# A change to a kernel

A Trainium2 kernel in raw Bass for eight cores. Each change is traced through the code before it is run; then its result is given, and at the end why.

## The inputs

From the reference program:

~~~python
D_MODEL = 2048
BATCH = 32
SEQ = 256
DEPTH = 1
DEC_BATCH = 8
DEC_SEQ = 1024
GRID_W = 64
D_MIX = D_MODEL
D_CHUNK = D_MIX // 2
D_SSM = D_MIX - D_CHUNK
CHUNK = 128
CHUNK_HEADS = 8
CHUNK_HEAD_DIM = D_CHUNK // CHUNK_HEADS
SSM_GROUP = 16
N_SSM_GROUPS = D_SSM // SSM_GROUP
SSM_STATE = 64
D_IN = 2 * D_CHUNK + D_SSM
D_FF = 4 * D_MODEL
N_MOD = 6
EPS = 1e-6
DT_MIN = 1e-3
DT_MAX = 1e-1
def setup_inputs(seed: int = 0) -> dict:
    key = jax.random.key(seed)
    ks = jax.random.split(key, 32)
    f32 = jnp.float32
    nrm = lambda k, shape, s: jax.random.normal(k, shape, f32) * s
    gain = lambda k, shape: 1.0 + 0.02 * jax.random.normal(k, shape, f32)
    lam_im_base = math.pi * jnp.arange(SSM_STATE, dtype=f32)
    return {
        "x_prompt": nrm(ks[0], (BATCH, SEQ, D_MODEL), 1.0),
        "x_sample": nrm(ks[1], (DEC_BATCH, DEC_SEQ, D_MODEL), 1.0),
        "state_ssm": nrm(ks[2], (DEC_BATCH, DEPTH, 2, 2, N_SSM_GROUPS, SSM_STATE), 0.3),
        "c": nrm(ks[3], (DEC_BATCH, D_MODEL), 1.0),
        "c_ctx": nrm(ks[4], (D_MODEL,), 1.0),
        "w_ada": nrm(ks[5], (DEPTH, D_MODEL, N_MOD * D_MODEL), 0.5 * D_MODEL ** -0.5),
        "b_ada": nrm(ks[6], (DEPTH, N_MOD * D_MODEL), 0.02),
        "g_pre_mix": gain(ks[7], (DEPTH, D_MODEL)),
        "w_in": nrm(ks[8], (DEPTH, D_MODEL, D_IN), D_MODEL ** -0.5),
        "chunk_w_s": nrm(ks[9], (DEPTH, CHUNK_HEADS, CHUNK, CHUNK), CHUNK ** -0.5),
        "chunk_b_s": gain(ks[10], (DEPTH, CHUNK_HEADS, CHUNK)),
        "chunk_g_v": gain(ks[11], (DEPTH, D_CHUNK)),
        "ssm_lam_re": -0.5 + 0.01 * jax.random.normal(ks[12], (DEPTH, 2, N_SSM_GROUPS, SSM_STATE), f32),
        "ssm_lam_im": lam_im_base + 0.01 * jax.random.normal(ks[13], (DEPTH, 2, N_SSM_GROUPS, SSM_STATE), f32),
        "ssm_log_dt": jax.random.uniform(ks[14], (DEPTH, 2, N_SSM_GROUPS), f32, math.log(DT_MIN), math.log(DT_MAX)),
        "ssm_b_re": nrm(ks[15], (DEPTH, 2, N_SSM_GROUPS, SSM_STATE, SSM_GROUP), (2 * SSM_GROUP) ** -0.5),
        "ssm_b_im": nrm(ks[16], (DEPTH, 2, N_SSM_GROUPS, SSM_STATE, SSM_GROUP), (2 * SSM_GROUP) ** -0.5),
        "ssm_c_re": nrm(ks[17], (DEPTH, 2, N_SSM_GROUPS, SSM_GROUP, SSM_STATE), 2.0 ** -0.5),
        "ssm_c_im": nrm(ks[18], (DEPTH, 2, N_SSM_GROUPS, SSM_GROUP, SSM_STATE), 2.0 ** -0.5),
        "ssm_d": nrm(ks[19], (DEPTH, D_SSM), 0.5),
        "w_glu": nrm(ks[20], (DEPTH, D_SSM, D_SSM), D_SSM ** -0.5),
        "b_glu": nrm(ks[21], (DEPTH, D_SSM), 0.02),
        "g_out_a": gain(ks[22], (DEPTH, D_CHUNK)),
        "g_out_b": gain(ks[23], (DEPTH, D_SSM)),
        "w_out": nrm(ks[24], (DEPTH, D_MIX, D_MODEL), D_MIX ** -0.5),
        "g_post_mix": gain(ks[25], (DEPTH, D_MODEL)),
        "g_pre_ffn": gain(ks[26], (DEPTH, D_MODEL)),
        "w_ff1": nrm(ks[27], (DEPTH, D_MODEL, D_FF), D_MODEL ** -0.5),
        "w_ff2": nrm(ks[28], (DEPTH, D_FF, D_MODEL), D_FF ** -0.5),
        "g_post_ffn": gain(ks[29], (DEPTH, D_MODEL)),
    }
~~~

## The kernel

This version passes the check below. Parts that the changes do not touch are left out, as marked.

~~~python
import contextlib
import math
import numpy as np
import concourse.bass as bass
import concourse.mybir as mybir
from concourse.bass_utils import run_bass_kernel_spmd
F32 = mybir.dt.float32
BF16 = mybir.dt.bfloat16
I32 = mybir.dt.int32
AF = mybir.ActivationFunctionType
ALU = mybir.AluOpType
AX = mybir.AxisListType
# ... lines 13 to 15 left out
ENGINES = ("pe", "act", "dve", "pool", "sp")
class Count:
    def __init__(self, sem, known, step=1):
        self.sem, self.known, self.step, self.n, self.at = sem, known, step, 0, {}
    def inc(self, inst, name=None):
        self.n += self.step
        inst.then_inc(self.sem, self.step)
        if name is not None:
            self.at[name] = self.n
# ... lines 25 to 32 left out
def build():
# ... lines 34 to 63 left out
    rec1_d = scratch("rec1", [32, 128, 772])
# ... lines 65 to 72 left out
    def words(a, n):
        return SB[:, a:a + n]
    A_HT, A_W, A_V, A_RING, A_WORK, A_MISC = 0, 16384, 24576, 32768, 36864, 50816
    taken = {}
    def carve(base, n):
        o = taken.get(base, 0)
        taken[base] = o + n
        return words(base + o, n)
# ... lines 81 to 94 left out
    BNS = words(A_MISC + taken[A_MISC], 192).rearrange("p (t a b) -> p t a b", t=8, a=4)
# ... lines 96 to 104 left out
    HT = [words(A_HT + u * 8192, 8192).bitcast(BF16).rearrange("p (k n) -> p k n", k=16) for u in range(2)]
    WV = [words(A_W + j * 4096, 4096).bitcast(BF16).rearrange("p (k n) -> p k n", k=16) for j in range(2)]
    VH = words(A_V, 8192).bitcast(BF16).rearrange("p (u h n) -> p u h n", u=2, h=8)
    RINGV = [words(A_RING + i * 1024, 1024).bitcast(BF16).rearrange("p (k n) -> p k n", k=16) for i in range(4)]
    XS = [words((A_W if i < 4 else A_V) + (i % 4) * 2048, 2048) for i in range(8)]
# ... lines 110 to 114 left out
    RINGA = [words(A_RING + i * 1024, 1024) for i in range(4)] + [words(A_W + taken[A_W] - 1024, 1024)]
# ... lines 116 to 134 left out
    YG = [words(A_HT + u * 8192, 8192).rearrange("p (o n) -> p o n", o=8) for u in range(2)]
    YGB = [words(A_W + u * 4096, 4096).bitcast(BF16).rearrange("p (o n) -> p o n", o=8) for u in range(2)]
    WG = words(A_RING, 4096).bitcast(BF16).rearrange("p (k n) -> p k n", k=8)
# ... lines 138 to 146 left out
    WO = [words(a, 4096).bitcast(BF16).rearrange("p (k n) -> p k n", k=16)
          for a in (A_WORK, A_WORK + 4096, A_HT, A_HT + 4096)]
    MO = [words((A_HT if t < 4 else A_WORK) + (t % 4) * 2048, 2048) for t in range(8)]
    A_H1 = A_HT + 8192
    ATV = [words(A_H1, 2048).bitcast(BF16), words(A_H1 + 2048, 2048).bitcast(BF16)]
    AT = [x.rearrange("p (c n) -> p c n", c=4) for x in ATV]
    RT = [words(A_H1 + 4096 + i * 512, 512) for i in range(4)]
    GF = words(A_H1 + 6144, 2048)
    RING2 = [words(A_RING + i * 2048, 2048) for i in range(2)]
    FFP = [words(A_TAIL + i * 2048, 2048).bitcast(BF16) for i in range(3)]
# ... lines 157 to 181 left out
    for (kind, n), need, last in wanted:
# ... lines 183 to 186 left out
        held_by[k], free_at[k] = len(psrc) - 1, last
# ... lines 188 to 202 left out
    def ff2_pieces(G):
        for h in range(2):
            r0 = (G % 16) * 512
            fsrc.append((("ff2", G, h),
                         w_ff2[r0:r0 + 512, h * 1024:(h + 1) * 1024].rearrange("(c p) n -> p c n", p=128)))
    ff1_pieces(0)
    for G in range(NG):
        if G + 1 < NG:
            ff1_pieces(G + 1)
        ff2_pieces(G)
    FIDX = {name: i for i, (name, _) in enumerate(fsrc)}
    sems = {}
    counts = {}
    known = {}
    def C(name, step=1):
        if name not in counts:
            if name not in sems:
                sems[name] = st.enter_context(nc.semaphore(name))
            counts[name] = Count(sems[name], known.get(name, {}), step)
        return counts[name]
    def barrier(e, me):
        mine = C("end_" + me)
        mine.inc(e.drain())
        for other in ENGINES:
            if other != me:
                e.wait_ge(C("end_" + other).sem, mine.n)
    A_G1 = A_HT + 8192
    BRI = carve(A_G1, 2048).rearrange("p (r g h) -> p r g h", r=2, g=64)
    BBR = carve(A_G1, 2048).rearrange("p (r g h) -> p r g h", r=2, g=64)
# ... lines 232 to 238 stand in the diff
    FREQ = carve(A_HT, 512)
    PTA = carve(A_HT, 512)
    PTB = carve(A_HT, 512)
    RSEL = carve(A_HT, 1024)[0:16, :]
    BTS = [carve(A_HT, 1024).bitcast(BF16) for _ in range(2)]
    G64 = [carve(A_HT, 64) for _ in range(20)]
    A_GEN = A_WORK
    taken[A_WORK] = 0
    PW = [carve(A_GEN, 576).rearrange("p (n g) -> p n g", n=9) for _ in range(2)]
    CRI = carve(A_GEN, 2048).rearrange("p (r g h) -> p r g h", r=2, g=64)
    CSB = [carve(A_GEN, 1728).bitcast(BF16).rearrange("p (g d w m) -> p g d w m", g=4, d=2, w=3) for _ in range(2)]
    STRP = [x.bitcast(BF16).rearrange("p (a n) -> p a n", a=2) for x in (carve(A_GEN, 240), FSR[:, 0:240])]
    BXP = carve(A_GEN, 2048).bitcast(BF16).rearrange("p (g r m) -> p g r m", g=64, r=2)
    JUNK = carve(A_GEN, 512).bitcast(BF16)
    DIAG = [carve(A_GEN, 128) for _ in range(4)]
    DDG = carve(A_GEN, 256).rearrange("p (g a h) -> p g a h", g=8, a=2)
    TV = [carve(A_GEN, 576) for _ in range(2)]
    TP = [carve(A_GEN, 576) for _ in range(2)]
    IDX = carve(A_GEN, 129)
    PCOL = carve(A_GEN, 2)
    C2T = carve(A_GEN, 32)
    R8 = carve(A_GEN, 64)
    assert A_GEN + taken[A_GEN] <= A_GEN_END and taken[A_HT] <= 8192 and taken[A_G1] <= 8192
    MAGIC = 12582912.0
    def xload(e, i):
        u, t = divmod(i, 8)
        C("ld_xs%d" % (i % 8), 16).inc(e.dma_start(out=XS[i % 8], in_=x_in[u][t * 128:(t + 1) * 128, :]), i)
    def sp_start(e):
        ld = C("ld_c", 16)
        ld.inc(e.dma_start(out=C2T, in_=c2t_d))
        ld.inc(e.dma_start(out=LAM, in_=lam_d))
        ld.inc(e.dma_start(out=FREQ, in_=idx_d.partition_broadcast(128)))
        ld.inc(e.dma_start(out=PCOL, in_=pos_d))
        ld.inc(e.dma_start(out=IDF, in_=ident_d))
        ld.inc(e.dma_start(out=IDX, in_=idx_d[0:129].partition_broadcast(128)))
        ld.inc(e.dma_start(out=VEC, in_=vec_d))
        ld.inc(e.dma_start(out=RSEL, in_=rsel_d), "small")
        lg = C("ld_g", 16)
        lg.inc(e.dma_start(out=BRI.rearrange("p r g h -> p (r g h)"), in_=bri_d))
        lg.inc(e.dma_start(out=CRI.rearrange("p r g h -> p (r g h)"), in_=cri_d))
        lg.inc(e.dma_start(out=DDG.rearrange("p g a h -> p (g a h)"), in_=ddiag_d))
        lg.inc(e.dma_start(out=H0.rearrange("p g r -> p (g r)"), in_=h0_d), "all")
        for i in range(8):
            xload(e, i)
        dv, ac, pe_, po = C("s_dve"), C("s_act"), C("s_pe"), C("s_pool")
        for gt in range(8):
            e.wait_ge(dv.sem, dv["pos", gt])
            C("st_xpos", 16).inc(e.dma_start(out=xpos_d[gt * 128:(gt + 1) * 128, :], in_=XS[gt]), gt)
            e.wait_ge(ac.sem, ac["bt", gt, 1])
            C("st_bt%d" % (gt % 2), 16).inc(
                e.dma_start(out=rec1_d[4 * gt:4 * gt + 4, :, 0:256].rearrange("g p w -> p g w"),
                            in_=BTS[gt % 2].bitcast(F32).rearrange("p (g w) -> p g w", g=4)), gt)
        xp = C("st_xpos", 16)
# ... lines 292 to 299 stand in the diff
        for gt in range(8):
            e.wait_ge(dv.sem, dv["cs", gt])
            e.wait_ge(po.sem, po["cs", gt])
            e.wait_ge(ac.sem, ac["cs", gt])
            C("st_cs%d" % (gt % 2), 16).inc(e.dma_start(out=rec2_d[4 * gt:4 * gt + 4].rearrange("g p x -> p g x"),
                                                        in_=CSB[gt % 2].rearrange("p g d w m -> p g (d w m)")), gt)
            if gt == 0:
                e.wait_ge(pe_.sem, pe_["T", 1])
                for i in range(12, 16):
                    xload(e, i)
            if gt >= 1:
                strip_store(e, gt - 1)
        strip_store(e, 7)
# ... lines 313 to 321 stand in the diff
        for w in range(4):
            dst = kst_d[8 * gt:8 * gt + 8].rearrange("(a w) h n -> w h a n", w=4)[w]
            C("st_k%d" % (gt % 2), 16).inc(e.dma_start(out=dst, in_=STRP[gt % 2][32 * w:32 * w + 16, :, :]), gt)
    def piece(e, i):
        if i >= len(psrc):
            return
        _, src, k, old, _ = psrc[i]
        if old is not None:
            kind, n = psrc[old][0]
            if kind == "ada" and n < 32:
                used, key = C("s_pe"), ("mod", n)
            elif kind == "ada":
                used, key = C("m_pe"), ("ada", n)
            elif kind == "ub":
                used, key = C("m_pe"), ("ub", n, 3)
            else:
                used, key = C("m_pe"), ("U", n * 4 + 3)
            e.wait_ge(used.sem, used[key])
        elif k == 4:
            pe_ = C("m_pe")
            e.wait_ge(pe_.sem, pe_["v", 15])
        C("piece%d" % k, 16).inc(e.dma_start(out=RINGV[k], in_=src), i)
    def piece_ready(e, name):
        i = PIDX[name]
        k = psrc[i][2]
        ld = C("piece%d" % k, 16)
        e.wait_ge(ld.sem, ld[i])
        return RINGA[k] if name[0] == "ada" else RINGV[k]
    def ada_matmuls(e, n, out):
        wv = piece_ready(e, ("ada", n))
        for i in range(4):
            for kk in range(4):
                mm = e.matmul(out[:, 2 * i:2 * i + 2], lhsT=wv[:, kk, i * 128:(i + 1) * 128], rhs=SCT[:, (n % 4) * 4 + kk, :],
                              start=False, stop=(n % 4 == 3 and n not in range(31) and i == 3 and kk == 3))
        return mm
    def pool_start(e):
        done, dv, ac, ld = C("s_pool"), C("s_dve"), C("s_act"), C("ld_c", 16)
        def tt(out, a, b, op, name=None):
            done.inc(e.tensor_tensor(out=out, in0=a, in1=b, op=op), name)
            e.wait_ge(done.sem, done.n)
        e.wait_ge(ld.sem, ld["small"])
        for i in range(5):
            piece(e, i)
        e.wait_ge(dv.sem, dv["bb"])
        for gt in range(8):
            for d in range(2):
                pr, pi, br, bi = gen_b(gt, d)
                t1, t2 = (x[:, 0:512].rearrange("p (g n h) -> p g n h", g=4, n=8) for x in TP)
                tt(t1, pr, bi, ALU.mult)
                tt(t2, pi, br, ALU.mult)
                if gt >= 2:
                    pe_ = C("s_pe")
                    e.wait_ge(pe_.sem, pe_["bt", gt - 2, 1])
                done.inc(e.tensor_tensor(out=BSB[gt % 2][:, :, d, 1, :].rearrange("p g (n h) -> p g n h", n=8), in0=t1, in1=t2,
                                         op=ALU.add), ("bs", gt))
                e.wait_ge(done.sem, done.n)
            for i in range(5 + 3 * gt, 8 + 3 * gt):
                piece(e, i)
        for i in range(29, 32):
            piece(e, i)
        for c in range(16):
# ... lines 383 to 389 stand in the diff
        for gt in range(8):
            for d in range(2):
                pr, pi, cr, cn = gen_c(gt, d)
                t1, t2 = (x[:, 0:576].rearrange("p (g n h) -> p g n h", g=4, n=9) for x in TP)
                tt(t1, pr, cn, ALU.mult)
                tt(t2, pi, cr, ALU.mult)
                if gt >= 2 and d == 0:
                    cs_free(e, gt)
                done.inc(e.tensor_tensor(out=CSB[gt % 2][:, :, d, 1, :].rearrange("p g (n h) -> p g n h", n=9), in0=t1, in1=t2,
                                         op=ALU.subtract), ("cs", gt))
                e.wait_ge(done.sem, done.n)
            if gt == 4:
                pe_ = C("s_pe")
                e.wait_ge(pe_.sem, pe_["T", 2])
                C("ld_wv0", 16).inc(e.dma_start(out=WV[0], in_=cols(w_in, 1024, 512)), "wv")
            if gt >= 5:
                pool_pieces(e, gt - 4, gt - 3)
        pool_pieces(e, 4, LAG)
    def pool_pieces(e, t0, t1):
        for i in range(32, len(psrc)):
            if t0 <= psrc[i][4] < t1:
                piece(e, i)
        if t0 <= 4 < t1:
            C("ld_wv1", 16).inc(e.dma_start(out=WV[1], in_=cols(w_in, 1536, 512)), "wv")
    def cs_free(e, gt):
        cs, pe_ = C("st_cs%d" % (gt % 2), 16), C("s_pe")
        e.wait_ge(cs.sem, cs[gt - 2])
        e.wait_ge(pe_.sem, pe_["k", gt - 2])
    def gen_b(gt, d):
        p2 = [(x[:, 7::-1, :] if d == 0 else x[:, 0:8, :]).rearrange("p n (g d) -> p d g n", d=2)[:, d, 4 * gt:4 * gt + 4, :]
# ... lines 420 to 429 left out
    def pe_start(e):
        done, ac, dv, po, ld, lg = C("s_pe"), C("s_act"), C("s_dve"), C("s_pool"), C("ld_c", 16), C("ld_g", 16)
# ... lines 432 to 438 left out
        def flip_b(gt):
            e.wait_ge(dv.sem, dv["bs", gt])
            e.wait_ge(po.sem, po["bs", gt])
# ... lines 442 to 449 left out
        def strips(gt):
            e.wait_ge(dv.sem, dv["cs", gt])
            e.wait_ge(po.sem, po["cs", gt])
            if gt >= 1:
                e.wait_ge(dv.sem, dv["strip", gt - 1])
# ... lines 455 to 498 left out
        strips(3)
        turn(3)
        strips(4)
        return strips
    def act_start(e):
        done, dv, pe_, ld = C("s_act"), C("s_dve"), C("s_pe"), C("ld_c", 16)
        e.wait_ge(ld.sem, ld["small"])
        done.inc(e.activation(out=SCT.rearrange("p k v -> p (k v)"), in_=C2T, func=AF.Silu), "sct")
        done.inc(e.activation(out=FREQ, in_=FREQ, func=AF.Exp, scale=-math.log(10000.0) / 512.0), "freq")
        done.inc(e.activation(out=G64[0], in_=LAM[:, 128:192], func=AF.Exp), "dt")
        e.wait_ge(dv.sem, dv["A"])
        done.inc(e.activation(out=G64[3], in_=G64[1], func=AF.Exp), "mag")
        done.inc(e.activation(out=RHO, in_=G64[1], func=AF.Exp, scale=8.0), "rho")
        e.wait_ge(dv.sem, dv["lamturn"])
        done.inc(e.activation(out=G64[5], in_=G64[4], func=AF.Sin, scale=-TWO_PI), "lamsin")
        done.inc(e.activation(out=G64[7], in_=G64[6], func=AF.Sin, scale=-TWO_PI, bias=HPI), "lamcos")
        for name, dst in (("col", POSC), ("row", ROWT)):
            np_ = 128 if name == "col" else 16
            e.wait_ge(dv.sem, dv["turn", name])
            done.inc(e.activation(out=dst[:, 0:512], in_=PTB[0:np_, :], func=AF.Sin, scale=-TWO_PI), ("psin", name))
            e.wait_ge(dv.sem, dv["abs", name])
            done.inc(e.activation(out=dst[:, 512:1024], in_=PTA[0:np_, :], func=AF.Sin, scale=-TWO_PI, bias=HPI[0:np_, :]), name)
        for gt in range(8):
            squares(e, gt)
            for b in range(2):
                e.wait_ge(pe_.sem, pe_["bt", gt, b])
                if gt >= 2:
                    stb = C("st_bt%d" % (gt % 2), 16)
                    e.wait_ge(stb.sem, stb[gt - 2])
                done.inc(e.activation(out=BTS[gt % 2][:, b * 1024:(b + 1) * 1024], in_=PS[2 + b][:, :].bitcast(BF16), func=AF.Copy),
# ... lines 529 to 539 stand in the diff
            done.inc(e.activation(out=tb[:, :, 0, :], in_=TBK[c % 2].rearrange("p (g n) -> p g n", g=4), func=AF.Sin, scale=-TWO_PI,
                                  bias=HPI), ("cos", c))
        start_root(e, 0)
# ... lines 543 to 557 stand in the diff
        if gt >= 2:
            cs_free(e, gt)
        e.wait_ge(dv.sem, dv["cs", gt])
        cb = CSB[gt % 2]
        done.inc(e.activation(out=cb[:, :, :, 2, :], in_=cb[:, :, :, 0, :], func=AF.Copy, scale=-1.0), ("cs", gt))
    def squares(e, i):
        done, dv = C("s_act"), C("s_dve")
        if i < 8:
            e.wait_ge(dv.sem, dv["pos", i])
        else:
            ld = C("ld_xs%d" % (i % 8), 16)
            e.wait_ge(ld.sem, ld[i])
        for h in range(2):
            if i or h:
                e.wait_ge(done.sem, done.n)
            done.inc(e.activation(out=JUNK, in_=XS[i % 8][:, h * 1024:(h + 1) * 1024], func=AF.Square,
                                  accum_out=smcol(2 * i + h)), ("sq", i))
    def start_root(e, q):
        done, dv = C("s_act"), C("s_dve")
        e.wait_ge(dv.sem, dv["ms", q])
        done.inc(e.activation(out=smcol(48 + 4 * q, 4), in_=smcol(32 + 4 * q, 4), func=AF.Sqrt, bias=EPSC, scale=1.0 / 2048.0),
                 ("root", q))
    def turned(e, q, ks):
        done, pe_ = C("s_act"), C("s_pe")
        u, h = divmod(q, 2)
# ... lines 583 to 591 stand in the diff
            done.inc(e.activation(out=HT[u][:, k, h * 512:(h + 1) * 512], in_=PS[(6, 7, 0, 1)[k % 4]][:, :], func=AF.Identity,
                                  scale=SCM[:, k, u:u + 1], bias=MODT[:, k, u:u + 1]), ("ht", q, k))
    def dve_start(e):
        done, ac, pe_, po, ld, lg = C("s_dve"), C("s_act"), C("s_pe"), C("s_pool"), C("ld_c", 16), C("ld_g", 16)
        def step(inst, name=None):
            done.inc(inst, name)
            e.wait_ge(done.sem, done.n)
        def tt(out, a, b, op, name=None):
            step(e.tensor_tensor(out=out, in0=a, in1=b, op=op), name)
        def turns(f, km, name, name2):
            step(e.tensor_scalar(out=km, in0=f, scalar1=MAGIC, scalar2=None, op0=ALU.add))
            step(e.scalar_tensor_tensor(out=f, in0=km, scalar=-MAGIC, in1=f, op0=ALU.add, op1=ALU.subtract), name)
            step(e.scalar_tensor_tensor(out=km, in0=f, scalar=-1.0, in1=f, op0=ALU.mult, op1=ALU.max), name2)
        done.inc(e.memset(ONESF, 1.0))
        done.inc(e.memset(EPSC, EPS))
        done.inc(e.memset(HPI, math.pi / 2))
        done.inc(e.memset(BXP[:, :, :, :], 0.0))
        done.inc(e.memset(PW[0][:, 0, :], 1.0))
        done.inc(e.memset(PW[1][:, 0, :], 0.0))
        e.wait_ge(ld.sem, ld["small"])
        done.inc(e.tensor_copy(out=IDB, in_=IDF))
        DT, A_, TH, MAG, F1, SINB, K1, COSB, DEN, INV, NR, CRr, CIi, TM = G64[0:14]
        LR, LI = LAM[:, 0:64], LAM[:, 64:128]
        e.wait_ge(ac.sem, ac["dt"])
        tt(A_, LR, DT, ALU.mult, "A")
        tt(TH, LI, DT, ALU.mult)
        step(e.tensor_scalar(out=F1, in0=TH, scalar1=1.0 / TWO_PI, scalar2=None, op0=ALU.mult))
        step(e.tensor_scalar(out=K1, in0=F1, scalar1=MAGIC, scalar2=None, op0=ALU.add))
        step(e.scalar_tensor_tensor(out=F1, in0=K1, scalar=-MAGIC, in1=F1, op0=ALU.add, op1=ALU.subtract))
        step(e.scalar_tensor_tensor(out=K1, in0=F1, scalar=-1.0, in1=F1, op0=ALU.mult, op1=ALU.max), "lamturn")
# ... lines 622 to 652 left out
        done.inc(e.tensor_tensor(out=DEN, in0=LR, in1=LR, op=ALU.mult))
        step(e.tensor_tensor(out=TM, in0=LI, in1=LI, op=ALU.mult))
        tt(DEN, DEN, TM, ALU.add)
        done.inc(e.reciprocal(out=INV, in_=DEN))
        step(e.tensor_scalar(out=NR, in0=LBR, scalar1=-1.0, scalar2=None, op0=ALU.add))
        done.inc(e.tensor_tensor(out=CRr, in0=NR, in1=LR, op=ALU.mult))
        step(e.tensor_tensor(out=TM, in0=LBI, in1=LI, op=ALU.mult))
        tt(CRr, CRr, TM, ALU.add)
        done.inc(e.tensor_tensor(out=CRr, in0=CRr, in1=INV, op=ALU.mult))
        done.inc(e.tensor_tensor(out=CIi, in0=LBI, in1=LR, op=ALU.mult))
# ... lines 663 to 696 left out
        e.wait_ge(po.sem, po["bs", 7])
# ... lines 698 to 710 left out
        for gt in range(8):
            for d in range(2):
# ... lines 713 to 716 left out
                if gt >= 2 and d == 0:
                    cs_free(e, gt)
                    e.wait_ge(ac.sem, ac["cs", gt - 2])
                step(e.tensor_tensor(out=CSB[gt % 2][:, :, d, 0, :].rearrange("p g (n h) -> p g n h", n=9), in0=t1, in1=t2,
                                     op=ALU.add), ("cs", gt))
# ... lines 722 to 726 left out
    def dve_strip(e, gt):
        done, pe_ = C("s_dve"), C("s_pe")
# ... lines 729 to 733 left out
        done.inc(e.tensor_copy(out=STRP[gt % 2], in_=pk))
        e.wait_ge(done.sem, done.n)
        done.inc(e.tensor_tensor(out=STRP[gt % 2][:, :, 112:128], in0=pk[:, :, 112:128], in1=DDG[:, gt, :, :], op=ALU.add), ("strip", gt))
    def start_rms(e, q, step):
        done, ac, pe_ = C("s_dve"), C("s_act"), C("s_pe")
        e.wait_ge(ac.sem, ac["sq", 4 * q + 3])
        ss = smcol(8 * q, 8).rearrange("p (t h) -> p t h", h=2)
        done.inc(e.tensor_tensor(out=smcol(32 + 4 * q, 4), in0=ss[:, :, 0], in1=ss[:, :, 1], op=ALU.add), ("ms", q))
# ... lines 742 to 757 left out
    def sp_main(e):
        pe_, ac, dv = C("m_pe"), C("m_act"), C("m_dve")
        def rec1(P):
            if P >= 3:
                e.wait_ge(dv.sem, dv["q", 2 * P - 5])
                po = C("m_pool")
                e.wait_ge(po.sem, po["q", 2 * P - 6])
            C("ld_rec1_%d" % (P % 3), 16).inc(e.dma_start(out=REC1[P % 3], in_=rec1_d[P]), P)
# ... lines 766 to 775 left out
        def shuffle(gt):
            ub = C("st_ub", 16)
# ... lines 778 to 797 left out
                    C("st_y2_%d" % (P % 2), 16).inc(e.dma_start(out=dst, in_=src), P)
        def head_load(h):
            lu = C("ld_u%d" % (h % 3), 16)
            lu.inc(e.dma_start(out=WSTF[h % 3], in_=wst_d[:, h * 128:(h + 1) * 128]))
            lu.inc(e.dma_start(out=BROW[h % 3], in_=brow_d[h * 128:(h + 1) * 128].partition_broadcast(128)), h)
        rec1(0)
        shuffle(0)
        rec1(1)
        toeplitz(0)
        for P in range(3):
            rec2(P)
        rec1(2)
        for t in range(LAG, SLOTS):
            s = t - LAG
            gt, i = divmod(s, 8)
            if i == 4 and gt < 7:
                shuffle(gt + 1)
            if i == 6 and gt < 7:
                toeplitz(gt + 1)
            if s % 2 == 0 and 2 <= s and s // 2 + 2 < 32:
                rec1(s // 2 + 2)
            if s % 2 == 1 and 7 <= s and (s - 7) // 2 + 3 < 32:
                rec2((s - 7) // 2 + 3)
            if s % 2 == 1 and s >= 5:
                store_y((s - 5) // 2)
            if t == 20:
                e.wait_ge(pe_.sem, pe_["v", 15])
                head_load(0)
                head_load(1)
                head_load(2)
# ... lines 828 to 841 stand in the diff
        done, dv, ac, pe_ = C("m_pool"), C("m_dve"), C("m_act"), C("m_pe")
        for t in range(LAG, SLOTS):
            s = t - LAG
            pool_pieces(e, t, t + 1)
            if s % 2 == 0:
                P = s // 2
                e.wait_ge(dv.sem, dv["scan", s])
                if P >= 2:
                    e.wait_ge(pe_.sem, pe_["y", P - 2])
                for w in range(2):
                    done.inc(e.tensor_tensor(out=q_view(s, w), in0=s_view(s), in1=tab(s, w, 0), op=ALU.mult), ("q", s))
            if 32 <= t < 64:
                pool_u(e, t - 32)
            if t == 64:
                pool_acc(e, 31)
                e.wait_ge(pe_.sem, pe_["ada", 95])
                C("ld_wg", 16).inc(e.dma_start(out=WG, in_=cols(w_glu, 0, 1024)), "wg")
    def pool_u(e, r):
        done, dv, ac = C("m_pool"), C("m_dve"), C("m_act")
        e.wait_ge(dv.sem, dv["Z", r])
        e.wait_ge(ac.sem, ac["U", r])
        done.inc(e.tensor_tensor(out=YT[r % 2], in0=YT[r % 2], in1=UTMP[r % 2], op=ALU.mult), ("ya", r))
        if r >= 1:
            pool_acc(e, r - 1)
    def pool_acc(e, r):
        done, ac = C("m_pool"), C("m_act")
        e.wait_ge(ac.sem, ac["sqa", r])
        if r >= 4:
            e.wait_ge(done.sem, done.at.get(("acc", r - 4), done.n))
            done.inc(e.tensor_tensor(out=ACCA[r % 4], in0=ACCA[r % 4], in1=SQA, op=ALU.add), ("acc", r))
    def s_view(s):
        return SST[s % 2].rearrange("p (a t c) -> p a t c", a=4, t=4)[:, :, :, 0:32]
    def tab(s, w, shift):
# ... lines 875 to 879 left out
    def pe_main(e, strips):
# ... lines 881 to 928 left out
        def out(P):
            gt = P // 4
            dv, po, ac = C("m_dve"), C("m_pool"), C("m_act")
# ... lines 932 to 934 left out
            e.wait_ge(po.sem, po["q", 2 * P])
            e.wait_ge(dv.sem, dv["q", 2 * P + 1])
            if P >= 1:
                e.wait_ge(ac.sem, ac["y", P - 1, 1])
            ct = [REC2[P % 3].rearrange("p (d w m) -> p d w m", d=2, w=3)[:, d, :, 16 - 16 * d:144 - 16 * d] for d in range(2)]
            o = (P % 2) * 256
            for g2 in range(2):
                e.matmul(PS[6 + g2][:, o:o + 256], lhsT=KTB[gt % 2][:, 2 * (P % 4) + g2, :], rhs=U2[gt % 2][:, 2 * (P % 4) + g2, :],
                         start=True, stop=False)
            terms = [(d, w, ri) for d in range(2) for w in range(2) for ri in range(2)]
            for n, (d, w, ri) in enumerate(terms):
                cw = {(0, 0): 0, (0, 1): 1, (1, 0): 1, (1, 1): 2}[w, ri]
                for g2 in range(2):
                    rows_ = slice(64 * g2, 64 * g2 + 64)
                    mm = e.matmul(PS[6 + g2][:, o:o + 256], lhsT=ct[d][rows_, cw, :], rhs=QQ[P % 2][rows_, d, w, ri * 256:(ri + 1) * 256],
                                  start=False, stop=(n == 7), tile_position=(64 * g2, 0))
            done.inc(mm, ("y", P))
        def mod(t):
            if t % 4 == 0:
                if t:
                    ac = C("m_act")
                    e.wait_ge(ac.sem, ac["ada", t - 1])
                else:
                    ac = C("s_act")
                    e.wait_ge(ac.sem, ac["bt", 7, 1])
                e.matmul(PS[3][:, 0:8].rearrange("p (k v) -> p k v", v=2), lhsT=IDF,
                         rhs=BADA[:, 32 + t:36 + t].unsqueeze(2).to_broadcast([128, 4, 2]), start=True, stop=False)
            done.inc(ada_matmuls(e, 32 + t, PS[3][:, 0:8]), ("ada", 32 + t))
        ht, bt = C("s_act"), C("s_act")
        e.wait_ge(ht.sem, ht["ht", 3, 15])
        e.wait_ge(bt.sem, bt["bt", 7, 1])
# ... lines 966 to 972 stand in the diff
                v(t)
            elif t < 64:
                uu(t - 32)
            if s >= 0:
                states(s)
                if s % 2 == 0 and s >= 4:
                    out((s - 4) // 2)
            if t < 64:
                mod(t)
            if t < 3:
                strips(5 + t)
        for P in (30, 31):
            out(P)
    def act_main(e):
        done, pe_, dv, po = C("m_act"), C("m_pe"), C("m_dve"), C("m_pool")
        def ub(gt, i):
            u, h = divmod(i, 2)
            if gt >= 1 and i == 0:
                st_ub = C("st_ub", 16)
                e.wait_ge(st_ub.sem, st_ub[gt - 1])
            e.wait_ge(pe_.sem, pe_["ub", gt, i])
            src = bank(("ub", gt, i))[:, :].rearrange("p (n j c) -> p j n c", n=4, j=8)
            dst = UBT[:, :, u, h * 64:(h + 1) * 64].rearrange("p j (n c) -> p j n c", n=4)
            done.inc(e.activation(out=dst, in_=src, func=AF.Copy), ("ub", gt, i))
        def v(s):
            cb, i = divmod(s, 16)
            u, n = divmod(i, 8)
            e.wait_ge(pe_.sem, pe_["v", s])
            p = bank(("v", s))
# ... lines 1002 to 1004 left out
        def uu(r):
            if r >= 2:
                e.wait_ge(po.sem, po["ya", r - 2])
            e.wait_ge(pe_.sem, pe_["U", r])
            done.inc(e.activation(out=UTMP[r % 2], in_=bank(("U", r))[:, :], func=AF.Copy), ("U", r))
        def ya(r):
            h, (u, hf) = r // 4, divmod(r % 4, 2)
            e.wait_ge(po.sem, po["ya", r])
            done.inc(e.activation(out=VH[:, u, h, hf * 512:(hf + 1) * 512], in_=YT[r % 2], func=AF.Copy, scale=GOA[:, h:h + 1]),
                     ("mt", r))
            if r >= 5:
                e.wait_ge(po.sem, po["acc", r - 1])
            done.inc(e.activation(out=ACCA[r % 4] if r < 4 else SQA, in_=YT[r % 2], func=AF.Square), ("sqa", r))
        def decay(s):
            if s >= 2:
                e.wait_ge(dv.sem, dv["scan", s - 2])
            done.inc(e.activation(out=D0[s % 2].rearrange("p (a t c) -> p a t c", a=4, t=4)[:, :, :, 1:33],
                                  in_=ONESF.rearrange("p (t c) -> p t c", t=4).unsqueeze(1).to_broadcast([128, 4, 4, 32]),
                                  func=AF.Copy, scale=RHO[:, s:s + 1]), ("d0", s))
        def gelu(P):
            e.wait_ge(pe_.sem, pe_["y", P])
            if P >= 2:
                sy = C("st_y2_%d" % (P % 2), 16)
                e.wait_ge(sy.sem, sy[P - 2])
            for g2 in range(2):
                done.inc(e.activation(out=Y2[P % 2][:, g2, :], in_=PS[6 + g2][:, (P % 2) * 256:(P % 2) * 256 + 256],
                                      func=AF.Gelu_apprx_tanh), ("y", P, g2))
        def mod(t):
            e.wait_ge(pe_.sem, pe_["ada", 32 + t])
            done.inc(e.activation(out=MODT[:, 29 + t:33 + t, :], in_=PS[3][:, 0:8].rearrange("p (k v) -> p k v", v=2), func=AF.Copy),
                     ("ada", t))
# ... lines 1036 to 1042 stand in the diff
            if ub_of(t):
                ub(*ub_of(t))
            if t < 32:
                v(t)
            elif t < 64:
                uu(t - 32)
            if s >= 4 and s % 2 == 0:
                gelu((s - 4) // 2)
            if t < 64 and t % 4 == 3:
                mod(t)
            if t < 3:
                act_cs(e, 5 + t)
            if t == 31:
                e.wait_ge(dv.sem, dv["msv"])
                done.inc(e.activation(out=smcol(48, 16), in_=smcol(32, 16), func=AF.Sqrt, bias=EPSC, scale=1.0 / 1024.0), "rootv")
            if 33 <= t < 65:
                ya(t - 33)
            if 0 <= s and s + 2 < 64:
                decay(s + 2)
        for P in (30, 31):
            gelu(P)
    def dve_main(e):
        done, pe_, ac, po = C("m_dve"), C("m_pe"), C("m_act"), C("m_pool")
        TMV = TMPP.rearrange("p (r u t c) -> p r u t c", r=2, u=2, t=4)
        VTV = VTL.rearrange("p (a t c) -> p a t c", a=4, t=4)
        VTU = VTL.rearrange("p (r u t c) -> p r u t c", r=2, u=2, t=4)
        def q(s):
            if s % 2:
                P = s // 2
                if P >= 2:
                    e.wait_ge(pe_.sem, pe_["y", P - 2])
                e.wait_ge(done.sem, done.at["scan", s])
                for w in range(2):
                    done.inc(e.tensor_tensor(out=q_view(s, w), in0=s_view(s), in1=tab(s, w, 0), op=ALU.mult), ("q", s))
# ... lines 1077 to 1080 left out
        def step(s):
# ... lines 1082 to 1089 left out
            done.inc(e.tensor_tensor(out=VTV[:, :, :, 1:33], in0=pv, in1=tab(s, 0, 1), op=ALU.mult))
            done.inc(e.tensor_tensor(out=TMPP.rearrange("p (a t c) -> p a t c", a=4, t=4), in0=pv, in1=tab(s, 1, 1), op=ALU.mult),
# ... lines 1092 to 1100 left out
            if s >= 2 and s % 2 == 0:
                e.wait_ge(po.sem, po["q", s - 2])
# ... lines 1103 to 1145 left out
    def yg_load(e, u, q):
        C("ld_yg%d" % (u * 4 + q), 16).inc(
            e.dma_start(out=YG[u][:, 2 * q:2 * q + 2, :], in_=y_d[u, 2 * q:2 * q + 2].rearrange("o p n -> p o n")), "yg")
    def sp_glu(e):
        dv, po = C("glu_dve"), C("glu_pool")
# ... lines 1151 to 1153 left out
        for u in range(2):
            yg_load(e, u, 3)
            if u == 0:
                e.wait_ge(dv.sem, dv["grow"])
                C("st_rows", 16).inc(e.dma_start(out=rows_d.rearrange("w v (k q) -> (w v k) q", q=128), in_=GROW), "rows")
                e.wait_ge(po.sem, po["ns"])
# ... lines 1160 to 1206 left out
        done.inc(e.transpose(out=PS[1][0:64, 0:128], in_=GCOL, identity=IDF), "grow")
# ... lines 1208 to 1227 left out
    def glu_total(e, u):
        done, ac, po = C("glu_pe"), C("glu_act"), C("glu_pool")
        for th in range(2):
            e.wait_ge(ac.sem, ac["mae", 2 * u + th])
            e.wait_ge(po.sem, po["acc", 16 * u + 14 + th])
            done.inc(e.matmul(PS[4 + 2 * u + th][:, :], lhsT=ONESF, rhs=ACCB[2 * u + th], start=True, stop=True), ("mb", u, th))
    def act_glu(e):
        done, pe_, dv, po = C("glu_act"), C("glu_pe"), C("glu_dve"), C("glu_pool")
        e.wait_ge(pe_.sem, pe_["ra"])
        done.inc(e.activation(out=smcol(0, 16), in_=PS[0][:, 0:16], func=AF.Sqrt, bias=EPSC, scale=1.0 / 1024.0), "rr")
# ... lines 1238 to 1267 left out
    def glu_square(e, i):
        done, dv, po = C("glu_act"), C("glu_dve"), C("glu_pool")
# ... lines 1270 to 1272 left out
        if o and i >= 4:
            j = i - 2 if (i - 2) % 16 >= 2 else i - 4 if (i - 4) >= 0 else None
            if j is not None and (j % 16) >= 2:
                e.wait_ge(po.sem, po["acc", j])
# ... lines 1277 to 1279 left out
        done.inc(e.activation(out=SQB[i % 2] if o else ACCB[a], in_=YG[u][:, o, th * 512:(th + 1) * 512], func=AF.Square), ("sqb", i))
# ... lines 1281 to 1290 left out
        done.inc(e.activation(out=MTB[u][:, o, :].rearrange("p (n j c) -> p j n c", n=8, j=8),
                              in_=YG[u][:, o, :].rearrange("p (j n c) -> p j n c", j=8, n=8), func=AF.Copy, scale=GOB[:, o:o + 1]),
                 ("mt", u, o))
# ... lines 1294 to 1299 left out
        done.inc(e.scalar_tensor_tensor(out=SCF, in0=MODT[:, 64:80, :], scalar=1.0, in1=GPF.unsqueeze(2).to_broadcast([128, 16, 2]),
                                        op0=ALU.add, op1=ALU.mult), "scf")
        e.wait_ge(ac.sem, ac["rr"])
        done.inc(e.reciprocal(out=RA, in_=smcol(0, 16)), "RA")
        e.wait_ge(pe_.sem, pe_["grow"])
        done.inc(e.tensor_copy(out=GROW, in_=PS[1][0:64, 0:128]), "grow")
# ... lines 1306 to 1321 left out
        done.inc(e.tensor_copy(out=YGB[u][:, o, :], in_=YG[u][:, o, :]), ("cast", u, o))
# ... lines 1323 to 1331 left out
        done.inc(e.tensor_tensor(out=ysl, in0=ysl, in1=SIGT[i % 2], op=ALU.mult), ("yg", i))
# ... lines 1333 to 1353 left out
        done.inc(e.bn_aggr(out=smcol(col, 2), in_=stats))
        e.wait_ge(done.sem, done.n)
        done.inc(e.scalar_tensor_tensor(out=smcol(col + 2), in0=smcol(col), scalar=smcol(col), in1=smcol(col + 1),
                                        op0=ALU.mult, op1=ALU.add), name)
    def act_root(e, done, col, name):
        done.inc(e.activation(out=smcol(col + 3), in_=smcol(col + 2), func=AF.Sqrt, bias=EPSC[:, 0:1], scale=1.0), name)
    def wo_load(e, j):
        C("ld_wo_%d" % j, 16).inc(e.dma_start(out=WO[j], in_=cols(w_out, j * 512, 512)), "wo")
    def ff_load(e, p):
# ... lines 1363 to 1368 left out
        if p >= 3:
            (k3, G3, h3), _ = fsrc[p - 3]
            used = C("ff1_pe") if k3 == "ff1" else C("ff2_pe")
            e.wait_ge(used.sem, used["last", G3, h3])
# ... lines 1373 to 1384 left out
    def sp_back(e):
        dv, ac, po, pe_ = C("back_dve"), C("back_act"), C("back_pool"), C("back_pe")
# ... lines 1387 to 1429 left out
    def keep_x1(e, i):
        po, sty = C("back_pool"), C("st_y_%d" % (i % 2), 16)
        e.wait_ge(po.sem, po["x1", i])
        sty.inc(e.dma_start(out=xrows(y_out[i // 8], i % 8), in_=XT[i % 2][:, :]), ("res", i))
    def load_x1(e, n, t):
        C("ld_x_%d" % (t % 2), 16).inc(e.dma_start(out=XF[t % 2][:, :], in_=xrows(y_out[n], t)), ("fin", n, t))
    def store_y(e, n, t):
        po, sty = C("ffn_pool"), C("st_y_%d" % (t % 2), 16)
        e.wait_ge(po.sem, po["y", n, t])
        sty.inc(e.dma_start(out=xrows(y_out[n], t), in_=XF[t % 2][:, :]), ("fin", n, t))
# ... lines 1440 to 1462 left out
        done.inc(e.tensor_tensor(out=XF[t % 2][:, :], in0=XF[t % 2][:, :], in1=MO[t], op=ALU.add), ("y", n, t))
# ... lines 1464 to 1510 left out
    def pe_ff1(e, G):
# ... lines 1512 to 1517 left out
        for i in range(8):
# ... lines 1519 to 1530 left out
            if i % 4 == 3:
                done.at["last", G, i // 4] = done.n
# ... lines 1533 to 1536 left out
    def pe_ff2(e, G):
        done, ac, dv = C("ff2_pe"), C("ffn_act"), C("ffn_dve")
        e.wait_ge(dv.sem, dv["sq", G, 7])
        for n, (t, nb) in enumerate(ff2_order(G)):
# ... lines 1541 to 1552 left out
            if G % 16 != 15 and n == 15:
                done.at["last", G, 0] = done.n
        done.at["last", G, 0] = done.at.get(("last", G, 0), done.n)
        done.at["last", G, 1] = done.n
# ... lines 1557 to 1642 left out
    def dve_back(e):
# ... lines 1644 to 1647 left out
        for i in range(17):
# ... lines 1649 to 1664 left out
            if i < 16:
                po = C("back_pool")
                e.wait_ge(po.sem, po["x1", i])
# ... lines 1668 to 1684 left out
    def dve_sq(e, G, ii):
        done, ac, p2 = C("ffn_dve"), C("ffn_act"), C("ff2_pe")
        for i in ii:
            cc, th = divmod(i, 2)
            if i == 0 and G >= 2:
                e.wait_ge(p2.sem, p2["last", G - 2, 1])
# ... lines 1691 to 1710 left out
        if G == 31:
            dve_fin(e, 1, 7)
    def dve_fin_stat(e, n, t):
        done = C("ffn_dve")
        e.wait_ge(done.sem, done.n)
        for c4 in range(4):
            done.inc(e.bn_stats(out=BNS[:, t, c4, :], in_=MO[t][:, c4 * 512:(c4 + 1) * 512]))
        dve_stat(e, done, BNS[:, t, :, :].rearrange("p a b -> p (a b)"), 4, 16 + t * 8, ("ms", n, t))
    def dve_fin(e, n, t):
        done, ac, gf = C("ffn_dve"), C("ffn_act"), C("ld_gf", 16)
        col = 16 + t * 8
        if t == 0:
            e.wait_ge(gf.sem, gf[n])
        e.wait_ge(ac.sem, ac["root", n, t])
        done.inc(e.reciprocal(out=smcol(col + 4), in_=smcol(col + 3)))
        e.wait_ge(done.sem, done.n)
        done.inc(e.scalar_tensor_tensor(out=MO[t], in0=MO[t], scalar=smcol(col + 4), in1=GF[:, :], op0=ALU.mult,
                                        op1=ALU.mult), ("fin", n, t))
    def prog_pe(e):
        strips = pe_start(e)
        pe_main(e, strips)
        barrier(e, "pe")
        pe_glu(e)
        pe_back(e)
    def prog_act(e):
        act_start(e)
        act_main(e)
        barrier(e, "act")
        act_glu(e)
# ... lines 1740 to 1760 stand in the diff
        sp_back(e)
    programs = (prog_pe, prog_act, prog_dve, prog_pool, prog_sp)
    for prog in programs:
        prog(DryEngine())
    known.update({name: c.at for name, c in counts.items()})
    counts.clear()
    with nc.Block() as block:
        block.tensor(prog_pe)
        block.scalar(prog_act)
        block.vector(prog_dve)
        block.gpsimd(prog_pool)
        block.sync(prog_sp)
    st.close()
    return nc
PERM128 = np.arange(128).reshape(16, 8).T.reshape(-1)
PERM = (np.arange(8)[:, None] * 128 + PERM128[None, :]).reshape(-1)
def _consts():
    q = np.arange(128)
    pos = np.zeros((128, 2), np.float32)
    pos[:, 0] = PERM128 % 64
    pos[0:16, 1] = np.arange(16)
    rsel = np.zeros((16, 1024), np.float32)
    rsel[PERM // 64, np.arange(1024)] = 1.0
    return dict(k_ident=np.eye(128, dtype=np.float32), k_idx=np.arange(512, dtype=np.float32), k_pos=pos, k_rsel=rsel)
def _states(a):
    rest = a.shape[3:]
    a = a.reshape((2, 32, 2, 64) + rest)
    a = a.transpose((2, 3, 1, 0) + tuple(range(4, 4 + len(rest))))
    return np.ascontiguousarray(a.reshape((128, 64) + rest))
# ... lines 1790 to 1842 left out
~~~

## The check

Each version is built for the chip and then run in the instruction-level simulator with its race detector on. The run must end, and the outputs must be finite and agree with the reference within bounds. A version can fail by a data race, a semaphore race, a deadlock, NaN or inf, wrong values, a read of memory that it has not written, or a refusal by the build. The simulator fills memory that was never written with NaN and refuses most reads of bytes that still belong to an earlier tile. The race detector takes semaphore waits and drains, with what follows from them, as order. Queue order serves between TensorE's matmuls and transposes, except in the row-tile case below; on another engine it does not order a compute instruction's write after an earlier compute instruction's read, whatever the distance. It also counts as data races, when nothing orders them, two engines on one PSUM bank and 32-partition quadrant, reads included; two matmuls from different row tiles of one tiling mode into one bank and quadrant; and two Pool instructions in which different Q7 cores both read or both write the same 16 partitions, the cores being counted from each operand's start partition. A wait on an engine's compute instruction covers its earlier compute instructions. Most reads of SBUF or PSUM bytes last written under another tensor's name are refused, padding included.

## Change 1, to the kernel above

~~~diff
--- before.py
+++ after.py
@@ -232,7 +232,7 @@
     BSB = [carve(A_G1, 1024).bitcast(BF16).rearrange("p (g d r m) -> p g d r m", g=4, d=2, r=2) for _ in range(2)]
     TBF = [words(A_G1 + i * 516, 516) for i in range(2)]
     TBK = [words(A_G1 + 1032 + i * 516, 516) for i in range(2)]
-    TAB = [words(A_G1 + 2064 + i * 1032, 1032).rearrange("p (g w n) -> p g w n", g=4, w=2) for i in range(2)]
+    TAB = [words(A_G1 + 2064 + i * 1032, 1032).rearrange("p (g w n) -> p g w n", g=4, w=2) for i in range(4)]
     LAM = carve(A_HT, 192)
     POSC = carve(A_HT, 1024)
     ROWT = carve(A_HT, 1024)[0:16, :]
@@ -292,8 +292,8 @@
         e.wait_ge(xp.sem, xp[7])
         for c in range(16):
             e.wait_ge(ac.sem, ac["cos", c])
-            C("st_tab%d" % (c % 2), 16).inc(e.dma_start(out=rec1_d[2 * c:2 * c + 2, :, 256:772].rearrange("g p w -> p g w"),
-                                                        in_=TAB[c % 2].rearrange("p (a g) w n -> p a (g w n)", a=2)), c)
+            C("st_tab%d" % (c % 4), 16).inc(e.dma_start(out=rec1_d[2 * c:2 * c + 2, :, 256:772].rearrange("g p w -> p g w"),
+                                                        in_=TAB[c % 4].rearrange("p (a g) w n -> p a (g w n)", a=2)), c)
         e.wait_ge(pe_.sem, pe_["T", 0])
         for i in range(8, 12):
             xload(e, i)
@@ -313,9 +313,14 @@
         ac_m, ub = C("m_act"), C("st_ub", 16)
         e.wait_ge(ac_m.sem, ac_m["ub", 0, 3])
         ub.inc(e.dma_start(out=ub_d[0], in_=UBT.rearrange("p j u c -> p (j u c)")), 0)
-        for name in ("st_bt0", "st_bt1", "st_tab0", "st_tab1", "st_cs0", "st_cs1", "st_k0", "st_k1", "st_ub"):
+        for name in ("st_bt0", "st_bt1", "st_tab0", "st_tab1", "st_tab2", "st_tab3", "st_cs0", "st_cs1", "st_k0", "st_k1", "st_ub"):
             c = C(name, 16)
             e.wait_ge(c.sem, c.n)
+        C("end_sp").inc(e.drain(), "gen")
+    def gen_done(e):
+        for name, last in (("s_pe", ("k", 7)), ("s_act", ("cs", 7)), ("s_dve", ("strip", 7)), ("s_pool", ("cs", 7)), ("end_sp", "gen")):
+            c = C(name)
+            e.wait_ge(c.sem, c[last])
     def strip_store(e, gt):
         dv = C("s_dve")
         e.wait_ge(dv.sem, dv["strip", gt])
@@ -383,7 +388,7 @@
             e.wait_ge(ac.sem, ac["cos", c])
             for w, dst in ((0, TFC), (1, TFS)):
                 done.inc(e.tensor_copy(out=dst[:, c * 16:c * 16 + 16].rearrange("p (g s) -> p g s", g=4),
-                                       in_=TAB[c % 2][:, :, w, 32:129:32]), ("tf", c))
+                                       in_=TAB[c % 4][:, :, w, 32:129:32]), ("tf", c))
         for i in range(32, len(psrc)):
             if psrc[i][4] < 0:
                 piece(e, i)
@@ -529,11 +534,11 @@
                          ("bt", gt, b))
         for c in range(16):
             e.wait_ge(dv.sem, dv["tturn", c])
-            if c >= 2:
-                tab, po = C("st_tab%d" % (c % 2), 16), C("s_pool")
-                e.wait_ge(tab.sem, tab[c - 2])
-                e.wait_ge(po.sem, po["tf", c - 2])
-            tb = TAB[c % 2]
+            if c >= 4:
+                tab, po = C("st_tab%d" % (c % 4), 16), C("s_pool")
+                e.wait_ge(tab.sem, tab[c - 4])
+                e.wait_ge(po.sem, po["tf", c - 4])
+            tb = TAB[c % 4]
             done.inc(e.activation(out=tb[:, :, 1, :], in_=TBF[c % 2].rearrange("p (g n) -> p g n", g=4), func=AF.Sin, scale=-TWO_PI),
                      ("sin", c))
             e.wait_ge(dv.sem, dv["tabs", c])
@@ -543,15 +548,20 @@
         turned(e, 0, range(16))
         act_cs(e, 0)
         start_root(e, 1)
-        turned(e, 1, range(16))
-        for q in (2, 3):
-            for t in range(4):
-                squares(e, 4 * q + t)
-            act_cs(e, 2 * q - 3)
-            start_root(e, q)
-            if q == 2:
-                act_cs(e, 2)
-            turned(e, q, range(16))
+        for n in range(4):
+            turned(e, 1, range(4 * n, 4 * n + 4))
+            if n:
+                squares(e, 7 + n)
+        squares(e, 11)
+        act_cs(e, 1)
+        start_root(e, 2)
+        act_cs(e, 2)
+        for n in range(4):
+            turned(e, 2, range(4 * n, 4 * n + 4))
+            squares(e, 12 + n)
+        act_cs(e, 3)
+        start_root(e, 3)
+        turned(e, 3, range(16))
         act_cs(e, 4)
     def act_cs(e, gt):
         done, dv = C("s_act"), C("s_dve")
@@ -583,9 +593,9 @@
         for k in ks:
             e.wait_ge(pe_.sem, pe_["t", q, k])
             if q in (0, 2) and k == 0:
-                for name in (("st_bt0", "st_bt1") if q == 0 else ("st_tab0", "st_tab1")):
-                    c = C(name, 16)
-                    e.wait_ge(c.sem, c[(6 if q == 0 else 14) + int(name[-1])])
+                for n in range(2 if q == 0 else 4):
+                    c = C("st_bt%d" % n if q == 0 else "st_tab%d" % n, 16)
+                    e.wait_ge(c.sem, c[6 + n if q == 0 else 12 + n])
                 if q == 2:
                     po = C("s_pool")
                     e.wait_ge(po.sem, po["tf", 15])
@@ -828,14 +838,13 @@
             if t >= 37 and t % 4 == 1 and t < 57:
                 e.wait_ge(dv.sem, dv["Z", t - 34])
                 head_load((t - 25) // 4)
-            if t == 66:
+            if t in (67, 71):
                 e.wait_ge(pe_.sem, pe_["U", 31])
                 for k in range(2):
                     sy = C("st_y2_%d" % k, 16)
                     e.wait_ge(sy.sem, sy[24 + k])
-                for u in range(2):
-                    for q in range(3):
-                        yg_load(e, u, q)
+                for u, q in ((0, 0), (0, 1)) if t == 67 else ((0, 2), (1, 0), (1, 1), (1, 2)):
+                    yg_load(e, u, q)
         for P in (30, 31):
             store_y(P)
     def pool_main(e):
@@ -966,7 +975,7 @@
         for t in range(SLOTS):
             s = t - LAG
             if s == 0:
-                barrier(e, "pe")
+                gen_done(e)
             if ub_of(t):
                 ub(*ub_of(t))
             if t < 32:
@@ -1036,7 +1045,7 @@
         for t in range(SLOTS):
             s = t - LAG
             if s == 0:
-                barrier(e, "act")
+                gen_done(e)
                 e.wait_ge(dv.sem, dv["pads"])
                 decay(0)
                 decay(1)
@@ -1740,21 +1749,21 @@
         act_back(e)
     def prog_dve(e):
         dve_start(e)
-        barrier(e, "dve")
+        gen_done(e)
         dve_main(e)
         barrier(e, "dve")
         dve_glu(e)
         dve_back(e)
     def prog_pool(e):
         pool_start(e)
-        barrier(e, "pool")
+        gen_done(e)
         pool_main(e)
         barrier(e, "pool")
         pool_glu(e)
         pool_back(e)
     def prog_sp(e):
         sp_start(e)
-        barrier(e, "sp")
+        gen_done(e)
         sp_main(e)
         barrier(e, "sp")
         sp_glu(e)
~~~

### Trace

1. Hunks in order.
 - `TAB` grows from 2 to 4 slots of 1032 words at A_G1+2064.
 - SP's table store uses `st_tab0..3` and `TAB[c % 4]`.
 - SP's final wait list gains `st_tab2`, `st_tab3`. A new `C("end_sp").inc(e.drain(), "gen")` and a new `gen_done` appear.
 - Pool's `tf` copies read `TAB[c % 4]`.
 - ACT's table loop waits 4 back instead of 2.
 - ACT's `turned`, `squares`, `act_cs` and `start_root` are reordered.
 - `turned` waits `st_tab0..3` at 12+n.
 - SP's `yg_load` calls split over t = 67 and t = 71.
 - The first `barrier` of all five engines becomes `gen_done`. The second `barrier` stays, and `barrier` itself is not edited.

2. Does `TAB` with four slots fit and touch something live? Slots lie at A_G1 offsets 2064, 3096, 4128 and 5160, ending at 6192. BRI takes 0..2048, BBR 2048..4096, BSB 4096..6144, and the region is 8192. So slots 2 and 3 newly lie over BSB. BSB is read by TensorE in `flip_b`; ACT waited `pe_["bt", 7, 1]` before its first table write, and that covers TensorE's earlier reads. The Pool and DVE writes of BSB preceded those through `bs` waits. The overlay is ordered. All are views of one `SB`, so no foreign tensor name arises.

3. Table ring. c = 0..3: no wait, fresh slots. c = 4: waits `st_tab0[0]` = 16 and `tf` 0, then overwrites slot 0. c = 15: slot 3, waits `tab[11]` and `tf` 11. Each of the four semaphores collects four increments (c = n, 4+n, 8+n, 12+n), and a following store on one semaphore depends on ACT having waited for the previous one, so counts are not mixed. `TBF`/`TBK` still alternate by two; their reuse sits in DVE's unseen lines, which wait on ACT and are untouched by the slot count.

4. `turned` at q = 2: loop n = 0..3 waits `st_tab%d`[12 + n], the last store of each, plus `tf` 15. HT[1] occupies A_G1 onward, so its writes follow all table reads. At q = 0 the loop gives `st_bt0[6]`, `st_bt1[7]`, as before.

5. ACT reorder: could it cycle? `squares(8)` needs `ld_xs0[8]`, which SP issues after `pe_["T", 0]`, and ACT has by then emitted all of q = 0 and four of q = 1. `squares(11)` precedes `start_root(e, 2)`, as `ms` 2 needs. `squares(12)` needs SP past `cs` 0 from ACT and `T` 1; `act_cs(e, 0)` and all q = 1 evacuations come earlier. `start_root(3)` follows `squares(15)`. DVE's interleaving of `start_rms` with `cs` is left out; the order of `act_cs` against `start_root` is kept for gt 1, 2 and 3. No cycle is visible.

6. `gen_done` coverage. TensorE's `("k", 7)` comes from `strips(7)` at t = 2, issued before s == 0. ACT's `("cs", 7)` comes from `act_cs(e, 7)` at t = 2. DVE's `strip` 7 and Pool's `cs` 7 end their start programs. SP's `gen` follows waits on all generation stores. SP's wait on `m_act` `ub 0 3` is met by ACT's work before s == 0. No generation engine waits on `gen` before producing its own part, so this phase gets through. Main-phase work issued by TensorE and ACT before s == 0 is no longer covered, but main-phase consumers use `m_` waits.

7. What becomes of `end_*` counts? The lines are `mine.inc(e.drain())` and `e.wait_ge(C("end_" + other).sem, mine.n)`. In the passing code every engine had one barrier before, so each `mine.n` was 2 at the second. Now TensorE, ACT, DVE and Pool have no earlier increment: their `mine.n` is 1. SP has incremented `end_sp` for `gen`: its counter is 1, and the barrier raises it to 2.

8. Consequence for SP: after `sp_main`, SP executes `wait_ge(end_pe, 2)`, then the same for act, dve and pool. Each of these reached only 1 at its single printed barrier. Consequence for the others: they wait for `end_sp >= 1`, already met by `gen`, so they pass without waiting for SP's drain.

9. Can something lift `end_pe` to 2 later? The printed programs show no further `barrier` after `pe_glu`/`pe_back`; parts of those functions are left out. Even with another barrier there, it would lie behind the gate work, which needs SP: `yg_load(e, u, 3)` sits in `sp_glu`, after SP's barrier, and so does the `rows` store. Blocks 6 and 7 of YG are never loaded while SP stands at its wait, so casts and squares of those cannot proceed. The cycle closes: SP waits for the engines' second increment, and the engines wait for SP's loads.

10. Does the dry pass hide this? It fills `known` from `at`; `counts.clear()` then resets n, and the real pass gives the same 1 and 2. `barrier` uses `mine.n`, no name lookup. The numbers stand.

11. `yg_load` split: t = 71 must be below SLOTS, whose definition is left out; 64 state steps after LAG make it plausible. Waits on `U` 31 and `st_y2` 24+k are kept and their stores were issued earlier. The WG load and others are unaffected.

12. Might a race be met first? Four engines leave the barrier without SP's drain, so gate writes could meet the last `store_y` transfers; a drain on SP is not shown to cover DMA completion anyway, and the gate buffers' overlaps are partly left out. That is possible, not shown. The hang at SP's second barrier is certain on every schedule. Forecast: deadlock, with SP waiting for `end_pe >= 2` and the gate phase waiting for SP's loads.

Verdict before the run: it deadlocks (chance of passing: 4 in 100).

### Result

The version deadlocked.

~~~text
DeadlockException: Deadlock detected!
simulate(): machine quiescent with 5 timeline(s) still parked — deadlock:
  Core 0: SP is stuck at I-28871 (EventSemaphore, just after kernel.py:808): end_pe (Sem128) is 1 and must be >= 2. Everything found on this core that adds to it has run; PE I-5726 (Drain, just after kernel.py:958) is the last in program order.
  Core 0: PE is stuck at I-5754 (EventSemaphore, just before kernel.py:1232): glu_dve (Sem134) is 8 and must be >= 9. DVE I-22535 (TensorCopy, kernel.py:1331) would add 1, but comes 1 instruction after I-22534, where DVE is stuck; 84 more instructions would add to it.
  Core 0: PL is stuck at I-27733 (EventSemaphore, just before kernel.py:1370): ld_yg7 (Sem185) is 0 and must be >= 16. SP I-28882 (DMACopy, kernel.py:1157) would add 16, but comes 11 instructions after I-28871, where SP is stuck.
  Core 0: ACT is stuck at I-19186 (EventSemaphore, just before kernel.py:1259): ld_yg3 (Sem173) is 0 and must be >= 16. SP I-28877 (DMACopy, kernel.py:1157) would add 16, but comes 6 instructions after I-28871, where SP is stuck.
  Core 0: DVE is stuck at I-22534 (EventSemaphore, just before kernel.py:1331): ld_yg3 (Sem173) is 0 and must be >= 16. SP I-28877 (DMACopy, kernel.py:1157) would add 16, but comes 6 instructions after I-28871, where SP is stuck.
~~~

## Trying a fix

Steps 7 to 9 found this: SP stands at `end_pe` 1, needing 2, while ACT and DVE wait for `ld_yg3` and Pool for `ld_yg7`, both loaded behind SP's barrier. The `"gen"` increment needs its own semaphore, leaving every `end_` count at one for `barrier`.

~~~diff
--- before.py
+++ after.py
@@ -317,7 +317,7 @@
             c = C(name, 16)
             e.wait_ge(c.sem, c.n)
-        C("end_sp").inc(e.drain(), "gen")
+        C("gen_sp").inc(e.drain(), "gen")
     def gen_done(e):
-        for name, last in (("s_pe", ("k", 7)), ("s_act", ("cs", 7)), ("s_dve", ("strip", 7)), ("s_pool", ("cs", 7)), ("end_sp", "gen")):
+        for name, last in (("s_pe", ("k", 7)), ("s_act", ("cs", 7)), ("s_dve", ("strip", 7)), ("s_pool", ("cs", 7)), ("gen_sp", "gen")):
             c = C(name)
             e.wait_ge(c.sem, c[last])
~~~

With `gen_sp` separate, each engine raises its own `end_` semaphore once and waits for 1 on the other four, so SP reaches `sp_glu` and the others wait for its drain. The patch takes one more semaphore. The larger risk is a race that the hang hid: `gen_done` orders only generation work, and some main-phase lines before `s == 0` are left out. The run already got into the gate phase, which favours a pass. Chance of passing: 82 in 100.

The patched version passed the check.

The run confirms that the version passes once `gen` has its own counter; it was not run on a chip. The patch cures the fault and gives up no overlap, only one semaphore. Waiting in `barrier` for each engine's own named total would also do. "`gen_done` orders only generation work" is false: SP's `gen` also follows its wait for `ub` 0 3 and the `st_ub` store.

## Why change 1 failed

`barrier` assumes equal counts on all five engines, because `e.wait_ge(C("end_" + other).sem, mine.n)` makes an engine's own total the threshold for every other engine. The rule comes from the code. Before the change every increment of these counters came from `barrier` itself, once per call on each engine, so the totals agreed. The kernel would be expected to hang on a chip too (not run): the Trainium skill's page on debugging hangs lists unsatisfiable semaphore waits as a usual cause of a kernel hang.

The trace in hindsight. The cause was reached. Steps 7 and 8 decided it, and step 9 closed the cycle.

Step 5 is false in "four of q = 1". `if n:` skips `squares` at n = 0, so `squares(8)` follows eight q = 1 evacuations; its conclusion does not change.

Step 6 is false in saying that Pool's `cs` 7 ends its start program. `pool_pieces(e, 4, LAG)` follows it, but the loads that it issues have semaphores of their own, so the forecast does not change. Step 6 is also too wide in "is no longer covered". A wait on an engine's compute instruction covers its earlier compute instructions, so the waits for TensorE's `("k", 7)` and ACT's `("cs", 7)` cover the main-phase work that those engines issued before them, and `gen` covers ACT's work up to `ub` 0 3. Only what comes later is left uncovered, and the forecast does not rest on it.

Step 6 rested on left-out lines for the main-phase `m_` waits and step 11 for SLOTS. The failing run shows that all engines got past `gen_done`, and the patched version passed with both hunks in place, though no run tested either alone.

Step 12 took its possible race to come from four engines not waiting for SP's drain. In the patched version they wait for it, but, as step 12 says, a drain on SP is not shown to cover DMA completion, so that wait alone does not rule the race out.

To carry over. When some calls of a counting barrier are replaced, list every increment of its counters on each engine and check that all engines arrive with the same count, above all where a new signal borrows one of those counters.
